# A change to a kernel

A Trainium2 kernel in raw Bass for eight cores. Each change is traced through the code before it is run; then its result is given, and at the end why.

## The reference

~~~python
import jax, jax.numpy as jnp
from jax import lax
import numpy as np
D_MODEL = 1024
BATCH = 8
SEQ = 4096
DEPTH = 1
HEAD_DIM = 128
HEADS_PER_GROUP = 4
DILATED_GROUPS = ((128, 1), (512, 4), (2048, 16))
N_GROUPS = 3
N_ATTN_HEADS = N_GROUPS * HEADS_PER_GROUP
ATTN_WIDTH = N_ATTN_HEADS * HEAD_DIM
ATTN_OUT_WIDTH = HEADS_PER_GROUP * HEAD_DIM
BLOCK = 128
CONV_WIDTH = D_MODEL
CONV_K = 3
D_FF = 4 * D_MODEL
N_MOD = 6
IN_COLS = 3 * ATTN_WIDTH + 3 * CONV_WIDTH + 2 * D_MODEL
EPS = 1e-6
NEG_INF = -1e30
kernel_name = "hybrid_dilated_attn_shortconv_gated_block"
def rmsnorm(x, g):
    xf = x.astype(jnp.float32)
    y = xf * lax.rsqrt(jnp.mean(xf * xf, axis=-1, keepdims=True) + EPS)
    return (y * g.astype(jnp.float32)).astype(x.dtype)
def alibi_slopes(n):
    return 2.0 ** (-8.0 * jnp.arange(1, n + 1, dtype=jnp.float32) / n)
def dilated_window_attention(q, k, v, window, dilation, slopes):
    B, S, H, E = q.shape
    n_win = window // dilation
    span = dilation * BLOCK
    s_pad = -(-S // span) * span
    L = s_pad // dilation
    nb = L // BLOCK
    def to_blocks(t):
        t = jnp.pad(t, ((0, 0), (0, s_pad - S), (0, 0), (0, 0)))
        t = t.reshape(B, L, dilation, H, E).transpose(0, 2, 1, 3, 4)
        return t.reshape(B, dilation, nb, BLOCK, H, E)
    def with_prev(t):
        prev = jnp.concatenate([jnp.zeros_like(t[:, :, :1]), t[:, :, :-1]], axis=2)
        return jnp.concatenate([prev, t], axis=3)
    qb = to_blocks(q)
    kw = with_prev(to_blocks(k))
    vw = with_prev(to_blocks(v))
    scores = jnp.einsum('brnqhe,brnkhe->brnhqk', qb, kw,
                        preferred_element_type=jnp.float32) * (E ** -0.5)
    qi = jnp.arange(BLOCK)[:, None]
    kj = jnp.arange(2 * BLOCK)[None, :]
    delta = BLOCK + qi - kj
    in_window = (delta >= 0) & (delta <= n_win)
    has_key = (jnp.arange(nb)[:, None, None] > 0) | (kj[None] >= BLOCK)
    mask = in_window[None] & has_key
    bias = -slopes[:, None, None] * (delta * dilation).astype(jnp.float32)
    scores = jnp.where(mask[:, None], scores + bias, NEG_INF)
    m = jnp.max(scores, axis=-1, keepdims=True)
    p = jnp.exp(scores - m)
    denom = jnp.sum(p, axis=-1, keepdims=True)
    o = jnp.einsum('brnhqk,brnkhe->brnqhe', p, vw.astype(jnp.float32))
    o = o / jnp.swapaxes(denom, 3, 4)
    lse = (m + jnp.log(denom))[..., 0]
    o = o.reshape(B, dilation, L, H, E).transpose(0, 2, 1, 3, 4).reshape(B, s_pad, H, E)[:, :S]
    lse = lse.transpose(0, 1, 2, 4, 3).reshape(B, dilation, L, H)
    lse = lse.transpose(0, 2, 1, 3).reshape(B, s_pad, H)[:, :S]
    return o, lse
def causal_short_conv(u, w):
    return lax.conv_general_dilated(
        u, w[:, None, :].astype(u.dtype), window_strides=(1,), padding=[(CONV_K - 1, 0)],
        dimension_numbers=('NWC', 'WIO', 'NWC'), feature_group_count=u.shape[-1])
def setup_inputs(seed: int = 0) -> dict:
    key = jax.random.key(seed)
    ks = jax.random.split(key, 16)
    f32 = jnp.float32
    nrm = lambda k, shape, s: jax.random.normal(k, shape, f32) * s
    return {
        "x": jax.random.normal(ks[0], (BATCH, SEQ, D_MODEL), f32),
        "c": jax.random.normal(ks[1], (BATCH, D_MODEL), f32),
        "w_ada": nrm(ks[2], (DEPTH, D_MODEL, N_MOD * D_MODEL), D_MODEL ** -0.5),
        "b_ada": nrm(ks[3], (DEPTH, N_MOD * D_MODEL), 0.01),
        "g_norm_mix": 1.0 + nrm(ks[4], (DEPTH, D_MODEL), 0.02),
        "w_in": nrm(ks[5], (DEPTH, D_MODEL, IN_COLS), D_MODEL ** -0.5),
        "b_gate": nrm(ks[6], (DEPTH, 2 * D_MODEL), 0.01),
        "conv_w": nrm(ks[7], (DEPTH, CONV_K, CONV_WIDTH), CONV_K ** -0.5),
        "w_branch_attn": nrm(ks[8], (DEPTH, ATTN_OUT_WIDTH, D_MODEL), ATTN_OUT_WIDTH ** -0.5),
        "w_branch_conv": nrm(ks[9], (DEPTH, CONV_WIDTH, D_MODEL), CONV_WIDTH ** -0.5),
        "w_out": nrm(ks[10], (DEPTH, D_MODEL, D_MODEL), D_MODEL ** -0.5),
        "g_norm_mlp": 1.0 + nrm(ks[11], (DEPTH, D_MODEL), 0.02),
        "w_mlp_in": nrm(ks[12], (DEPTH, D_MODEL, D_FF), D_MODEL ** -0.5),
        "w_mlp_out": nrm(ks[13], (DEPTH, D_FF, D_MODEL), D_FF ** -0.5),
        "g_norm_final": 1.0 + nrm(ks[14], (D_MODEL,), 0.02),
    }
def reference(x, c, w_ada, b_ada, g_norm_mix, w_in, b_gate, conv_w, w_branch_attn,
              w_branch_conv, w_out, g_norm_mlp, w_mlp_in, w_mlp_out, g_norm_final):
    B, S, D = x.shape
    slopes = alibi_slopes(N_ATTN_HEADS)
    widths = [ATTN_WIDTH] * 3 + [CONV_WIDTH] * 3 + [D_MODEL]
    split_pts = [int(s) for s in np.cumsum(widths)]
    c_act = jax.nn.silu(c)
    for l in range(DEPTH):
        mod = (c_act @ w_ada[l] + b_ada[l])[:, None, :]
        shift1, scale1, gate1, shift2, scale2, gate2 = jnp.split(mod, N_MOD, axis=-1)
        h = rmsnorm(x, g_norm_mix[l]) * (1.0 + scale1) + shift1
        proj = h @ w_in[l]
        q, k, v, cb, cc, cx, g_a, g_b = jnp.split(proj, split_pts, axis=-1)
        q = q.reshape(B, S, N_ATTN_HEADS, HEAD_DIM)
        k = k.reshape(B, S, N_ATTN_HEADS, HEAD_DIM)
        v = v.reshape(B, S, N_ATTN_HEADS, HEAD_DIM)
        outs, lses = [], []
        for gi, (window, dilation) in enumerate(DILATED_GROUPS):
            hs = slice(gi * HEADS_PER_GROUP, (gi + 1) * HEADS_PER_GROUP)
            o_g, lse_g = dilated_window_attention(q[:, :, hs], k[:, :, hs], v[:, :, hs],
                                                  window, dilation, slopes[hs])
            outs.append(o_g)
            lses.append(lse_g)
        w_grp = jax.nn.softmax(jnp.stack(lses), axis=0)
        o_attn = jnp.einsum('gbsh,gbshe->bshe', w_grp, jnp.stack(outs))
        y_attn = o_attn.reshape(B, S, ATTN_OUT_WIDTH).astype(x.dtype) @ w_branch_attn[l]
        u = causal_short_conv(cc * cx, conv_w[l])
        y_conv = (cb * u) @ w_branch_conv[l]
        ba, bb = jnp.split(b_gate[l], 2)
        merged = jax.nn.sigmoid(g_a + ba) * y_attn + jax.nn.sigmoid(g_b + bb) * y_conv
        x = x + gate1 * (merged @ w_out[l])
        h2 = rmsnorm(x, g_norm_mlp[l]) * (1.0 + scale2) + shift2
        x = x + gate2 * (jnp.square(jax.nn.relu(h2 @ w_mlp_in[l])) @ w_mlp_out[l])
    return rmsnorm(x, g_norm_final)
~~~

## The kernel

This version passes the check below. Parts that the changes do not touch are left out, as marked.

~~~python
import numpy as np
import concourse.bass as bass
import concourse.mybir as mybir
from concourse.alu_op_type import AluOpType as ALU
from concourse.bass_utils import run_bass_kernel_spmd
F32 = mybir.dt.float32
BF16 = mybir.dt.bfloat16
AF = mybir.ActivationFunctionType
D = 1024
S = 4096
NT = S // 128
KC = D // 128
DFF = 4096
IN_COLS = 9728
EPS = 1e-6
DIL = (1, 4, 16)
N_HEADS = 12
ENGS = ('pe', 'act', 'dve', 'pool', 'sp')
QSEMS = {'sp': 24, 'pool': 8, 'act': 8}
NEG = -30000.0
ROWB = 207 * 1024
CELL = 64
class Op:
    __slots__ = ('eng', 'fn', 'deps', 'is_dma', 'signal', 'rank', 'sem', 'cnt', 'prev', 'idx')
class Prog:
    def __init__(self):
        self.ops = {e: [] for e in ENGS}
        self.last = {}
        self.users = {}
        self.seen = {}
# ... lines 31 to 56 left out
    def add(self, eng, fn, reads=(), writes=(), rk=(), wk=(), is_dma=False, extra=()):
        op = Op()
        op.eng = eng
        op.fn = fn
        op.is_dma = is_dma
        op.signal = False
        op.rank = 0
        op.sem = None
        op.cnt = 0
        op.prev = None
        op.idx = len(self.ops[eng])
        rc = set(rk)
        for a in reads:
            rc.update(self.cells(a))
        wc = set(wk)
        for a in writes:
            wc.update(self.cells(a))
        deps = {}
        def dep(o):
            if o.is_dma:
                deps[id(o)] = o
            else:
                have = deps.get(o.eng)
                if have is None or have.idx < o.idx:
                    deps[o.eng] = o
        for c in rc | wc:
            w = self.last.get(c)
            if w is not None:
                dep(w)
        for c in wc:
            u = self.users.get(c)
            if u:
                for o in u.values():
                    dep(o)
                self.users[c] = {}
            self.last[c] = op
        me = id(op) if is_dma else eng
        for c in rc - wc:
            u = self.users.get(c)
            if u is None:
                u = self.users[c] = {}
            u[me] = op
        for o in extra:
            dep(o)
        op.deps = list(deps.values())
        self.ops[eng].append(op)
        return op
    def emit(self, nc):
# ... lines 105 to 116 left out
        psem = {e: nc.alloc_semaphore('prog_' + e) for e in ('pe', 'act', 'dve', 'pool')}
        for q in ENGS:
# ... lines 119 to 121 left out
            sems = [nc.alloc_semaphore('dma_%s_%d' % (q, i)) for i in range(n_s)]
            recent = [None] * n_s
            n = 0
            for op in self.ops[q]:
                if op.is_dma:
                    i = n % n_s
                    op.sem = sems[i]
                    op.prev = recent[i]
                    op.cnt = (recent[i].cnt if recent[i] is not None else 0) + 16
                    recent[i] = op
                    n += 1
        prog = self
        def emit_eng(e, E):
            known = {}
            def need(waits, d, pec):
                if d.is_dma:
                    key, val = d.sem, d.cnt
                else:
                    if d.eng == 'pe' and pec:
                        return
                    key, val = psem[d.eng], d.rank
                    assert val > 0
                k = id(key)
                if k not in waits or waits[k][1] < val:
                    waits[k] = (key, val)
            for op in prog.ops[e]:
                waits = {}
                pec = (e == 'pe' and not op.is_dma)
                for d in op.deps:
                    need(waits, d, pec)
                if op.is_dma and op.prev is not None:
                    need(waits, op.prev, False)
                for k, (sem, val) in waits.items():
                    if known.get(k, 0) >= val:
                        continue
                    E.wait_ge(sem, val)
                    known[k] = val
                if op.fn is None:
                    continue
                ins = op.fn(E)
                if op.is_dma:
                    ins.then_inc(op.sem, 16)
                elif op.signal:
                    ins.then_inc(psem[e], 1)
        with nc.Block() as block:
            @block.tensor
            def _(E):
                emit_eng('pe', E)
            @block.scalar
            def _(E):
                emit_eng('act', E)
            @block.vector
            def _(E):
                emit_eng('dve', E)
            @block.gpsimd
            def _(E):
                emit_eng('pool', E)
            @block.sync
            def _(E):
                emit_eng('sp', E)
class Builder:
    def __init__(self):
        nc = self.nc = bass.Bass('TRN2', target_bir_lowering=False)
        self.P = Prog()
        self.big = nc.alloc_sbuf_tensor('big', [128, ROWB // 4], F32)
        self.ps = [nc.alloc_psum_tensor('ps%d' % b, [128, 512], F32) for b in range(8)]
        self.stores = []
        self.bank = 0
    def din(self, name, shape, dt=F32):
        return self.nc.dram_tensor(name, list(shape), dt, kind='ExternalInput').ap()
    def dint(self, name, shape, dt):
        return self.nc.dram_tensor(name, list(shape), dt, kind='Internal').ap()
    def f32(self, kb, n, parts=128):
        o = int(kb * 1024)
        assert o % 64 == 0 and o + 4 * n <= ROWB, (kb, n)
        return self.big[0:parts, o // 4: o // 4 + n]
    def bf16(self, kb, n, parts=128):
        o = int(kb * 1024)
        assert o % 64 == 0 and o + 2 * n <= ROWB, (kb, n)
        return self.big[0:parts, o // 4: o // 4 + n // 2].bitcast(BF16)
    def psf(self, b):
        return self.ps[b][:, :]
    def psb(self, b):
        return self.ps[b][:, :].bitcast(BF16)
    def next_bank(self):
        b = self.bank % 8
        self.bank += 1
        return b
    def mm(self, out, lhsT, rhs, start, stop):
        return self.P.add('pe', lambda E: E.matmul(out, lhsT=lhsT, rhs=rhs, start=start, stop=stop),
                          reads=[lhsT, rhs], writes=[out])
    def tr(self, out, in_, identity):
        return self.P.add('pe', lambda E: E.transpose(out=out, in_=in_, identity=identity),
                          reads=[in_, identity], writes=[out])
    def act(self, out, in_, func, bias=None, scale=None, accum=None):
        kw = {}
        rd = [in_]
        wr = [out]
        if bias is not None:
            kw['bias'] = bias
            rd.append(bias)
        if scale is not None:
            kw['scale'] = scale
            if not isinstance(scale, float):
                rd.append(scale)
        if accum is not None:
            kw['accum_out'] = accum
            wr.append(accum)
        return self.P.add('act', lambda E: E.activation(out=out, in_=in_, func=func, **kw), reads=rd, writes=wr)
    def tt(self, eng, out, a, b, op):
        return self.P.add(eng, lambda E: E.tensor_tensor(out=out, in0=a, in1=b, op=op), reads=[a, b], writes=[out])
    def ts(self, eng, out, a, s1, s2, op0, op1=None):
        rd = [a] + [s for s in (s1, s2) if s is not None and not isinstance(s, float)]
        kw = {} if op1 is None else {'op1': op1}
        return self.P.add(eng, lambda E: E.tensor_scalar(out=out, in0=a, scalar1=s1, scalar2=s2, op0=op0, **kw),
                          reads=rd, writes=[out])
    def stt(self, eng, out, a, s, b, op0, op1):
        rd = [a, b] + ([] if isinstance(s, float) else [s])
        return self.P.add(eng, lambda E: E.scalar_tensor_tensor(out=out, in0=a, scalar=s, in1=b, op0=op0, op1=op1),
                          reads=rd, writes=[out])
    def cp(self, eng, out, a):
        return self.P.add(eng, lambda E: E.tensor_copy(out=out, in_=a), reads=[a], writes=[out])
    def memset(self, eng, out, v):
        return self.P.add(eng, lambda E: E.memset(out, v), writes=[out])
    def dma(self, q, out, in_, rk=(), wk=(), store=False, after=()):
        o = self.P.add(q, lambda E: E.dma_start(out=out, in_=in_), reads=[in_], writes=[out], rk=rk, wk=wk,
                       is_dma=True, extra=after)
        if store:
            self.stores.append(o)
        return o
def front(B, io, C):
    P = B.P
    hT, idb, ones32, modc, onesc = C['hT'], C['idb'], C['ones32'], C['modc'], C['ones32'][:, 0:1]
    ring = [B.f32(68.5 + 8 * i, 2048) for i in range(3)]
    half_ring = [B.f32(k + 4 * i, 1024) for k, m in ((68.5, 6), (108.5, 4)) for i in range(m)]
    accm = B.f32(92.5, 2048)
    wv = [B.bf16(100.5 + 8 * i, 8 * 512).rearrange('p (k n) -> p k n', k=8) for i in range(3)]
    xt = [B.f32(k, D) for k in (124.5, 128.5, 140.5, 144.5, 156.5, 160.5)]
    xn = [B.bf16(172.5 + 2 * i, D) for i in range(4)]
    junk = B.bf16(180.5, D)
    vst = [B.bf16(194.5 + 4 * i, 2048).rearrange('p (j i e) -> p j i e', j=4, i=4) for i in range(3)]
    vlast = [B.bf16(k, 2048).rearrange('p (j i e) -> p j i e', j=4, i=4) for k in (124.5, 128.5, 172.5)]
    id32 = B.f32(206.5, 128)
    n = {'v': 0, 'g': 0}
    def load_x(t):
        if t < 8:
            for i in range(4):
                r = t * 512 + i * 128
                B.dma('sp', xt[(t * 4 + i) % 6], io['x'][r:r + 128, :])
    B.dma('sp', C['c_sb'], io['ccol'])
    B.dma('sp', id32, io['ident'])
    load_x(0)
    def ada_load(p, k):
        B.dma('sp', ring[(p * 8 + k) % 3], io['wa2'][p - 1, k])
    def ada(p, k):
        w, c = ring[(p * 8 + k) % 3], C['cact'][:, k:k + 1]
        if k == 0:
            return B.ts('dve', accm, w, c, None, ALU.mult)
        return B.stt('dve', accm, w, c, accm, ALU.mult, ALU.add)
    def ada_half(h, k):
        B.dma('sp', half_ring[(h * 8 + k) % 10], io['wa1'][h, k])
    def sum_half(h, k):
        hs = slice(h * 1024, (h + 1) * 1024)
        w, c = half_ring[(h * 8 + k) % 10], C['cact'][:, k:k + 1]
        if k == 0:
            return B.ts('dve', accm[:, hs], w, c, None, ALU.mult)
# ... lines 288 to 300 left out
    def stats(t):
        st = C['stat'][t]
        tiles = [xt[(t * 4 + i) % 6] for i in range(4)]
        for i in range(4):
            o = B.act(junk, tiles[i], AF.Square, accum=st[:, i:i + 1])
        B.ts('dve', st[:, 0:4], st[:, 0:4], 1.0 / D, EPS, ALU.mult, ALU.add)
        B.act(st[:, 4:8], st[:, 0:4], AF.Sqrt)
        P.add('dve', lambda E: E.reciprocal(out=st[:, 8:12], in_=st[:, 4:8]), reads=[st[:, 4:8]],
              writes=[st[:, 8:12]])
        for i in range(4):
            B.ts('dve', xn[i], tiles[i], st[:, 8 + i:9 + i], None, ALU.mult)
        return o
    def flip(t, kp):
        b = B.next_bank()
        for kk in range(2):
            k = kp * 2 + kk
            for i in range(4):
                c0 = kk * 512 + i * 128
                B.tr(B.psb(b)[:, c0:c0 + 128], xn[i][:, k * 128:(k + 1) * 128], idb)
        if t == 0:
            B.act(hT[:, t, kp * 2:kp * 2 + 2, :], B.psb(b).rearrange('p (k t) -> p k t', k=2), AF.Copy)
            return
        for kk in range(2):
            k = kp * 2 + kk
            B.act(hT[:, t, k, :], B.psb(b)[:, kk * 512:(kk + 1) * 512], AF.Identity,
                  bias=modc[:, 8 + k:9 + k], scale=modc[:, k:k + 1])
    stats(0)
    for kp in range(4):
        flip(0, kp)
    direct = (2, 5, 7)
    pm = B.psf(B.next_bank())
    def columns(q0, w, rhs):
        for c in range(8):
            B.mm(pm[:, q0 + c:q0 + c + 1], w[:, c * 128:(c + 1) * 128], rhs, True, True)
    for q, (h, k) in enumerate(pieces):
        dst, bias = (modc[:, 8:16], C['bcol'][:, 0:8]) if h == 0 else (modc[:, 0:8], C['bcol'][:, 8:16])
        if k in direct:
# ... lines 338 to 341 left out
            if k == 7:
                B.tt('dve', dst, pm[:, h * 32 + 8:h * 32 + 16], bias, ALU.add)
                for c0 in (h * 32 + 16, h * 32, h * 32 + 24):
                    B.tt('dve', dst, pm[:, c0:c0 + 8], dst, ALU.add)
        else:
            o = sum_half(h, k)
        if q + 10 < 16:
            ada_half(*pieces[q + 10])
        if q == 8:
            C['load_w'](0, after=[o])
            B.dma('pool', wv[0], io['wv'][0], after=[o])
    load_x(1)
    B.stt('dve', modc[:, 0:8], modc[:, 0:8], 1.0, C['gcol'][:, 0:8], ALU.add, ALU.mult)
    for k in range(8):
        B.ts('dve', hT[:, 0, k, :], hT[:, 0, k, :], modc[:, k:k + 1], modc[:, 8 + k:9 + k], ALU.mult, ALU.add)
    def gate_bias(v, col0):
        m0 = 16 if v == 0 else 40
        for k in range(8):
            blk = accm[:, col0 + k * 128:col0 + (k + 1) * 128]
            B.stt('dve', blk, idb, C['bcol'][:, m0 + k:m0 + k + 1], blk, ALU.mult, ALU.add)
    def gate_rows(v, col0, bank):
        for half in range(2):
# ... lines 364 to 368 left out
    def sums(col0, bank):
        b = bank()
        for k in range(8):
            B.mm(B.psf(b)[:, k:k + 1], accm[:, col0 + k * 128:col0 + (k + 1) * 128], onesc, True, True)
        return B.psf(b)[:, 0:8]
    def late_piece(q):
        p, k = 1 + q // 8, q % 8
        def piece(bank):
            ada(p, k)
            if q + 3 < 16:
                ada_load(1 + (q + 3) // 8, (q + 3) % 8)
            if k == 7:
                gate_bias(p - 1, 0 if p == 1 else 1024)
        return piece
    def end_1(bank):
        gate_rows(0, 0, bank)
        B.tt('dve', modc[:, 24:32], sums(1024, bank), C['bcol'][:, 24:32], ALU.add)
    def end_2(bank):
        gate_rows(1, 1024, bank)
# ... lines 388 to 391 left out
    def value(t, g, i):
        b = C['fill_bank']() if t == 7 and g else B.next_bank()
        at = slice(i * 128, (i + 1) * 128) if g == 0 else slice(i, 512, 4)
        for k in range(8):
            B.mm(B.psf(b), hT[:, t, k, at], wv[g][:, k, :], k == 0, k == 7)
        s = vlast[g] if t == 7 else vst[n['g'] % 3]
        src = B.psf(b).rearrange('p (j e) -> p j e', j=4)
        n['v'] += 1
        if n['v'] % 2:
            B.cp('dve', s[:, :, i, :], src)
        else:
            B.act(s[:, :, i, :], src, AF.Copy)
        if i < 3:
            return
        n['g'] += 1
        if g < 2:
            dst = io['vd'][4 * g:4 * g + 4, :, 4 * t:4 * t + 4, :].rearrange('j p i e -> p j (i e)')
            B.dma('sp', dst, s.rearrange('p j i e -> p j (i e)'), wk=[('vd', g, t)])
            return
        for a in range(4):
            c = t // 4 * 16 + a * 4
            dst = io['vd'][8:12, t % 4 * 32:t % 4 * 32 + 32, c:c + 4, :].rearrange('j p i e -> p j (i e)')
            B.dma('sp', dst, s[a:128:4].rearrange('p j i e -> p j (i e)'), wk=[('vd', 2, t, a)])
    work = [(0, -1), (0, 0), (1, -1), (1, 0), (0, 1), (1, 1), (0, 2), (1, 2)]
    work += [(t, g) for t in range(2, 8) for g in range(-1, 3)]
    for t, g in work:
        if g < 0:
            for u in C['qk'](0, t):
                u(B.next_bank)
            if t >= 2:
                B.dma('sp', io['hTd'][t], hT[:, t], wk=[('hTd', t)])
            if t == 2:
                C['load_bias'](0)
                C['load_bias'](1)
            if t == 3:
                C['load_w'](1, after=[P.ops['pe'][-1]])
            if t == 0:
                o = stats(1)
                load_x(2)
                for p in (1, 2):
                    B.dma('pool', wv[p], io['wv'][p], after=[o])
            continue
        for i in range(4):
            value(t, g, i)
            if t >= 1 and g == 1 and i == 0 and t < 7:
                stats(t + 1)
                load_x(t + 2)
            if t >= 1 and g == 2 and t < 7:
                flip(t + 1, i)
            if t >= 1 and (g == 0 and i == 1 or t % 2 == 0 and g == 1 and i == 2):
                late.pop(0)(B.next_bank)
        if g == 0:
            C['load_v0'](t)
        if t == 0 and g == 0:
            for kp in range(4):
                flip(1, kp)
            for q in range(3):
                ada_load(1, q)
        if t == 7 and g == 1:
            C['scores'](0)
            C['scores'](1)
class Attention:
    def __init__(self, B, io, C):
        self.B, self.io, self.C = B, io, C
        self.acc = B.f32(100.5, 2 * S).rearrange('p (c t) -> p c t', c=2)
        self.q = [B.bf16(132.5, S), B.bf16(140.5, S)]
        self.k = [B.bf16(148.5, S), B.bf16(156.5, S)]
        self.v = [B.bf16(164.5 + 8 * i, S).rearrange('p (b e) -> p b e', b=32) for i in range(2)]
        self.w = [B.bf16(182.5 + 4 * i, 8 * 256).rearrange('p (k m n) -> p k m n', k=8, m=2) for i in range(2)]
        self.bias = [B.f32(190.5 + 2 * i, 512) for i in range(2)]
        self.sb = [B.f32(194.5 + 2 * i, 512) for i in range(3)]
        self.p = [B.bf16(200.5 + i, 512) for i in range(3)]
        self.psum = [B.bf16(205.5 + i / 2, 256).rearrange('p (b q) -> p b q', b=2) for i in range(3)]
        self.heads = [(j, g) for j in range(4) for g in (0, 2, 1)]
        self.fill = 0
        self.sums, self.inv = [], []
# ... lines 468 to 470 left out
    def load_w(self, hi, after=()):
# ... lines 472 to 476 left out
    def load_v0(self, t):
        self.B.dma('sp', self.v[0][:, 4 * t:4 * t + 4, :], self.io['vd'][0][:, 4 * t:4 * t + 4, :], rk=[('vd', 0, t)])
    def load_v(self, hi):
        j, g = self.heads[hi]
        rk = [('vd', g, t) for t in range(8)] if g < 2 else [('vd', 2, t, a) for t in range(8) for a in range(4)]
        self.B.dma('sp', self.v[hi % 2], self.io['vd'][4 * g + j], rk=rk)
    def qk(self, hi, t, kdve=lambda t: False):
        B = self.B
# ... lines 485 to 507 left out
    def scores(self, step):
        B = self.B
# ... lines 510 to 527 left out
    def pv(self, step):
        B = self.B
# ... lines 530 to 550 left out
        st = r + d * 128 * m
# ... lines 552 to 557 left out
    def finalize(self):
        B = self.B
# ... lines 560 to 569 left out
    def run(self, last_fill, load_next):
# ... lines 571 to 573 left out
        for step in range(192):
# ... lines 575 to 584 left out
            if step == 0 or (pm == 14 and hi < 11):
                H = 1 if step == 0 else hi + 2
# ... lines 587 to 613 left out
class Tail:
    def __init__(self, B, io, C):
        self.B, self.io, self.C = B, io, C
        self.wc = [B.bf16(k, 8 * 384).rearrange('p (k m n) -> p k m n', k=8, m=3) for k in (180.5, 20.5, 26.5)]
        self.hc = [B.bf16(4.5 + 8 * i, 8 * 512).rearrange('p (k t) -> p k t', k=8) for i in range(2)]
        self.yT = B.bf16(40.5, 8 * 512).rearrange('p (k t) -> p k t', k=8)
        self.ccs = [B.f32(k, 512) for k in (48.5, 203.5)]
        self.ub = [B.f32(50.5 + 2 * i, 512) for i in range(2)]
        self.tb = [B.f32(60.5 + 2 * i, 512) for i in range(2)]
        self.z = [B.f32(54.5 + 2.0625 * i, 514) for i in range(2)]
        g0 = (132.5, 148.5, 164.5)
        self.wg = [B.bf16(k, 28 * 128).rearrange('p (k n) -> p k n', k=28) for k in g0]
        self.wo = B.bf16(100.5, 8 * D).rearrange('p (k n) -> p k n', k=8)
        self.mrg = B.bf16(116.5, 8 * 512).rearrange('p (k t) -> p k t', k=8)
        self.h2s = B.bf16(124.5, 8 * 512).rearrange('p (k t) -> p k t', k=8)
        self.xt = [B.f32(k, D) for k in (139.5, 143.5, 155.5, 159.5)]
        self.xn = [B.bf16(171.5 + 2 * i, D) for i in range(4)]
        self.sa = [B.f32(32.5 + 2 * i, 512) for i in range(2)]
        self.sb = [B.f32(186.5 + 2 * i, 512) for i in range(2)]
        self.tm = [B.f32(36.5 + 2 * i, 512) for i in range(2)]
        self.g1b = B.f32(190.5, D)
        self.junk = B.bf16(196.5, D)
        at = (58.625, 20.5, 48.5, 4.5, 12.5, 40.5, 28.5, 180.5)
        self.w1 = [B.bf16(k, 8 * 512).rearrange('p (k n) -> p k n', k=8) for k in at]
        at = (100.5, 108.5, 116.5, 124.5, 132.5, 140.5, 148.5, 156.5)
        self.w2 = [B.bf16(k, 4 * D).rearrange('p (a n) -> p a n', a=4) for k in at]
        self.fT = B.bf16(68.5, 32 * 512).rearrange('p (j t) -> p j t', j=32)
        self.h2 = [B.bf16(k, 8 * 512).rearrange('p (k t) -> p k t', k=8) for k in (199.0, 164.5)]
        self.xo = [B.f32(172.5 + 4 * i, D) for i in range(2)]
        self.gfb = B.f32(36.5, D)
        self.g2b = B.f32(190.5, D)
        self.rl = [B.f32(k, 512) for k in (56.5, 188.5)]
        self.n = {'conv': 0, 'gate': 0, 'tm': 0, 'st': 0, 'rl': 0, 'cl': 0, 'gl': 0, 'cast': 4}
        self.carry = C['carry']
    def load_conv(self):
        i = self.n['cl']
        if i >= 64:
            return
        self.n['cl'] += 1
        self.B.dma('sp', self.wc[i % 3], self.io['wcb'][i % 8], rk=[('wcb', i % 8)])
    def load_gate(self):
        i = self.n['gl']
        if i >= 64:
            return
        self.n['gl'] += 1
        self.B.dma('sp', self.wg[i % 3], self.io['wgb'][i % 8], rk=[('wgb', i % 8)])
    def load_h(self, t):
        if 2 <= t < 8:
            self.B.dma('sp', self.hc[t % 2], self.io['hTd'][t], rk=[('hTd', t)])
    def load_x(self, t, i):
        r = t * 512 + i * 128
        self.B.dma('sp', self.xt[i], self.io['x'][r:r + 128, :])
    def cast_next(self):
        k = self.n['cast']
        if k < 8:
            self.n['cast'] += 1
            self.B.dma('pool', self.io['w2b'][k], self.io['w2'][k], wk=[('w2b', k)])
    def load_w1(self, j):
        self.B.dma('pool', self.w1[j], self.io['w1'][j])
    def load_w2(self, j):
        self.B.dma('sp', self.w2[j], self.io['w2b'][j], rk=[('w2b', j)])
    def conv_units(self, t):
        B, C = self.B, self.C
# ... lines 677 to 725 left out
    def gate(self, t, f):
        B, C = self.B, self.C
        w = self.wg[self.n['gate'] % 3]
        s = self.n['gate'] % 2
        self.n['gate'] += 1
        h = self.hc[t % 2]
        ts = slice(t * 512, (t + 1) * 512)
        for k0, bias, dst in ((12, C['bgate'][:, f:f + 1], self.sa[s]), (20, C['bgate'][:, 8 + f:9 + f], self.sb[s])):
            b = B.next_bank()
            for k in range(8):
                B.mm(B.psf(b), w[:, k0 + k, :], h[:, k, :], k == 0, k == 7)
            B.act(dst, B.psf(b), AF.Sigmoid, bias=bias)
        b = B.next_bank()
        for k in range(4):
            B.mm(B.psf(b), w[:, k, :], C['oT'][:, k, ts], k == 0, k == 3)
        B.tt('dve', self.tm[s], B.psf(b), self.sa[s], ALU.mult)
        b = B.next_bank()
        for k in range(8):
            B.mm(B.psf(b), w[:, 4 + k, :], self.yT[:, k, :], k == 0, k == 7)
        B.tt('dve', self.sb[s], B.psf(b), self.sb[s], ALU.mult)
        B.tt('pool', self.mrg[:, f, :], self.tm[s], self.sb[s], ALU.add)
        self.load_gate()
    def square(self, src, col):
        self.B.act(self.junk, src, AF.Square, accum=col)
    def rstd(self, st, n):
        B = self.B
        B.ts('dve', st[:, 0:n], st[:, 0:n], 1.0 / D, EPS, ALU.mult, ALU.add)
        B.act(st[:, 4:4 + n], st[:, 0:n], AF.Sqrt)
        B.P.add('dve', lambda E: E.reciprocal(out=st[:, 8:8 + n], in_=st[:, 4:4 + n]),
                reads=[st[:, 4:4 + n]], writes=[st[:, 8:8 + n]])
        return st[:, 8:8 + n]
    def next_stat(self):
        st = self.C['stat'][self.n['st'] % 32]
        self.n['st'] += 1
        return st
    def out(self, t, i):
        B = self.B
        x = self.xt[i]
        for half in range(2):
            hs = slice(half * 512, (half + 1) * 512)
            b = B.next_bank()
            for f in range(8):
                B.mm(B.psf(b), self.mrg[:, f, i * 128:(i + 1) * 128], self.wo[:, f, hs], f == 0, f == 7)
            tm = self.tm[self.n['tm'] % 2]
            self.n['tm'] += 1
            B.tt('dve', tm, B.psf(b), self.g1b[:, hs], ALU.mult)
            B.tt('dve', x[:, hs], tm, x[:, hs], ALU.add)
        r = t * 512 + i * 128
        B.dma('sp', self.io['x1s'][r:r + 128, :], x, wk=[('x1s', t, i)])
        if i == 0:
            self.sums = self.next_stat()
        self.square(x, self.sums[:, i:i + 1])
        if i == 3:
            rs = self.rstd(self.sums, 4)
            for n in range(4):
                B.ts('dve', self.xn[n], self.xt[n], rs[:, n:n + 1], None, ALU.mult)
    def flip(self, t):
        B, C = self.B, self.C
        for kp in range(4):
            b = B.next_bank()
            for kk in range(2):
                k = kp * 2 + kk
                for i in range(4):
                    c0 = kk * 512 + i * 128
                    B.tr(B.psb(b)[:, c0:c0 + 128], self.xn[i][:, k * 128:(k + 1) * 128], C['idb'])
            for kk in range(2):
                k = kp * 2 + kk
                B.act(self.h2s[:, k, :], B.psb(b)[:, kk * 512:(kk + 1) * 512], AF.Identity,
                      bias=C['modc'][:, 24 + k:25 + k], scale=C['modc'][:, 16 + k:17 + k])
        B.dma('sp', self.io['h2d'][t], self.h2s, wk=[('h2d', t)])
    def load_h2(self, t):
        if t < 8:
            self.B.dma('sp', self.h2[t % 2], self.io['h2d'][t], rk=[('h2d', t)])
    def mlp_in(self, t, j):
        B = self.B
        b = B.next_bank()
        for k in range(8):
            B.mm(B.psf(b), self.w1[j // 4][:, k, (j % 4) * 128:(j % 4 + 1) * 128], self.h2[t % 2][:, k, :],
                 k == 0, k == 7)
        rl = self.rl[self.n['rl'] % 2]
        self.n['rl'] += 1
        B.act(rl, B.psf(b), AF.Relu)
        B.tt('dve', self.fT[:, j, :], B.psf(b), rl, ALU.mult)
# ... lines 809 to 812 left out
    def mlp_out(self, t, i):
        B = self.B
        q = t * 4 + i
        x = self.xo[q % 2]
        st = self.next_stat()
        parts = ((0, 512), (512, 512)) if q < 31 else ((0, 512), (512, 256), (768, 256))
        for n, (c0, w) in enumerate(parts):
            hs = slice(c0, c0 + w)
            b = B.next_bank()
            for j in range(32):
                B.mm(B.psf(b)[:, 0:w], self.fT[:, j, i * 128:(i + 1) * 128], self.w2[j // 4][:, j % 4, hs],
                     j == 0, j == 31)
            tm = self.rl[self.n['rl'] % 2][:, 0:w]
            self.n['rl'] += 1
            B.tt('dve', tm, B.psf(b)[:, 0:w], self.g2b[:, hs], ALU.mult)
            B.tt('dve', x[:, hs], tm, x[:, hs], ALU.add)
            if q == 31:
                B.act(self.junk[:, 0:w], x[:, hs], AF.Square, accum=st[:, n:n + 1])
                if n == 0:
                    B.tt('pool', x[:, hs], x[:, hs], self.gfb[:, hs], ALU.mult)
                if n == 1:
                    B.tt('dve', st[:, 0:1], st[:, 0:1], st[:, 1:2], ALU.add)
                    B.ts('dve', st[:, 0:1], st[:, 0:1], 1.0 / D, EPS, ALU.mult, ALU.add)
        if q < 31:
            self.square(x, st[:, 0:1])
            rs = self.rstd(st, 1)
            B.stt('dve', x, x, rs, self.gfb, ALU.mult, ALU.mult)
            B.dma('sp', self.io['out'][q * 128:(q + 1) * 128, :], x, store=True)
        else:
            B.ts('dve', st[:, 3:4], st[:, 2:3], 1.0 / D, st[:, 0:1], ALU.mult, ALU.add)
            B.act(st[:, 4:5], st[:, 3:4], AF.Sqrt)
            rs = st[:, 8:9]
            B.P.add('dve', lambda E: E.reciprocal(out=rs, in_=st[:, 4:5]), reads=[st[:, 4:5]], writes=[rs])
            for n in range(2):
                hs = slice(n * 512, (n + 1) * 512)
                if n == 0:
                    B.act(x[:, hs], x[:, hs], AF.Copy, scale=rs)
                else:
                    B.stt('dve', x[:, hs], x[:, hs], rs, self.gfb[:, hs], ALU.mult, ALU.mult)
                B.dma('sp', self.io['out'][q * 128:(q + 1) * 128, hs], x[:, hs], store=True)
        self.load_xo(q + 2)
# ... lines 854 to 857 left out
    def run(self):
        B, io = self.B, self.io
# ... lines 860 to 864 left out
        for t in range(1, 8):
            for q, u in enumerate(self.conv_units(t)):
                u(B.next_bank)
                if q % 6 == 2:
                    self.load_x(t - 1, q // 6)
            if t == 7:
                self.load_h2(0)
            for i in range(4):
                self.out(t - 1, i)
            if t < 7:
                self.load_h(t + 1)
            for f in range(8):
                self.gate(t, f)
                if f == 1:
                    self.flip(t - 1)
                if f == 3 and t < 6:
                    self.cast_next()
                elif f == 3 and t == 6:
                    self.load_w1(0)
                elif t == 7 and f in (0, 3, 6):
                    self.load_w1(f // 3 + 1)
                if t == 7 and f >= 4:
                    self.load_x(7, f - 4)
        for j in (4, 5, 6, 7):
            self.load_w1(j)
        for j in range(4):
            self.mlp_in(0, j)
        for i in range(4):
            self.out(7, i)
        for j in range(4, 8):
            self.mlp_in(0, j)
        self.flip(7)
        for j in range(8):
            self.load_w2(j)
        B.dma('sp', self.g2b, io['gbd'][1], rk=[('gbd', 1, 0), ('gbd', 1, 1)])
        B.dma('sp', self.gfb, io['gvec'][0:1, :].partition_broadcast(128))
        self.load_xo(0)
        self.load_xo(1)
        for j in range(8, 32):
            self.mlp_in(0, j)
        for t in range(8):
            self.load_h2(t + 1)
            if t:
                for j in range(32):
                    self.mlp_in(t, j)
            for i in range(4):
                self.mlp_out(t, i)
def build_program():
    B = Builder()
    io = {}
    for name, shape in (('x', [S, D]), ('ccol', [128, 8]), ('wa1', [2, 8, 128, D]), ('wa2', [2, 8, 128, 2 * D]),
                        ('gvec', [1, D]), ('bcol', [128, 48]), ('gcol', [128, 24]), ('bgate', [128, 16]),
                        ('convw', [128, 24]), ('wqk', [12, 128, 8, 2, 128]), ('wv', [3, 128, 8, 512]),
                        ('wcv', [8, 128, 8, 3, 128]), ('wgt', [8, 128, 28, 128]), ('wo', [128, 8, D]),
                        ('w1', [8, 128, 8, 512]), ('w2', [8, 128, 4, D]), ('abias', [N_HEADS, 128, 512]),
                        ('ident', [128, 128])):
        io[name] = B.din(name, shape)
    io['out'] = B.nc.dram_tensor('out', [S, D], F32, kind='ExternalOutput').ap()
    for name, shape, dt in (('x1s', [S, D], F32), ('gbd', [2, 128, D], F32), ('w2b', [8, 128, 4, D], BF16), ('vd', [12, 128, 32, 128], BF16), ('hTd', [8, 128, 8, 512], BF16),
                            ('h2d', [8, 128, 8, 512], BF16), ('wcb', [8, 128, 8, 3, 128], BF16),
                            ('wgb', [8, 128, 28, 128], BF16)):
        io[name] = B.dint(name, shape, dt)
    C = {}
    C['idb'] = B.bf16(0, 128)
    C['onesb'] = B.bf16(0.25, 128)
    C['ones32'] = B.f32(0.5, 128)
    C['modc'] = B.f32(1, 32)
    C['bgate'] = B.f32(1.125, 16)
    C['convw'] = B.f32(1.1875, 24)
# ... lines 934 to 942 left out
    pre = []
    def cast(out, in_, wk):
        pre.append(lambda: B.dma('pool', out, in_, wk=wk))
    for c in range(8):
# ... lines 947 to 972 left out
        prev = np.where(dprev <= 128, -c * dprev, NEG)
# ... lines 974 to 979 left out
def make_in_maps(inputs, cores):
# ... lines 981 to 985 left out
    def rows(w):
        return w.reshape(w.shape[0] // 128, 128, w.shape[1]).transpose(1, 0, 2)
    def cut(w, n):
        return [w[:, i:i + n] for i in range(0, w.shape[1], n)]
    q, k, v, cb, cc, cx, ga, gb = np.split(w_in, [1536, 3072, 4608, 5632, 6656, 7680, 8704], axis=1)
# ... lines 991 to 1018 left out
_CACHE = {}
# ... lines 1020 to 1028 left out
~~~

## The check

Each version is built for the chip and then run in the instruction-level simulator with its race detector on. The run must end, and the outputs must be finite and agree with the reference within bounds. A version can fail by a data race, a semaphore race, a deadlock, NaN or inf, wrong values, a read of memory that it has not written, or a refusal by the build. The simulator fills memory that was never written with NaN and refuses most reads of bytes that still belong to an earlier tile.

## Change 1, to the kernel above

~~~diff
--- before.py
+++ after.py
@@ -179,6 +179,10 @@
             @block.sync
             def _(E):
                 emit_eng('sp', E)
+def cut(a, n, m):
+    return a.rearrange('p (n m d) -> p n m d', n=n, m=m)
+def spread(a, n, m):
+    return a.rearrange('p (n m d) -> p m n d', n=n, m=m)
 class Builder:
     def __init__(self):
         nc = self.nc = bass.Bass('TRN2', target_bir_lowering=False)
@@ -213,6 +217,8 @@
     def tr(self, out, in_, identity):
         return self.P.add('pe', lambda E: E.transpose(out=out, in_=in_, identity=identity),
                           reads=[in_, identity], writes=[out])
+    def blocks(self, out, in_):
+        return self.P.add('dve', lambda E: E.transpose(out=out, in_=in_), reads=[in_], writes=[out])
     def act(self, out, in_, func, bias=None, scale=None, accum=None):
         kw = {}
         rd = [in_]
@@ -252,7 +258,8 @@
 def front(B, io, C):
     P = B.P
     hT, idb, ones32, modc, onesc = C['hT'], C['idb'], C['ones32'], C['modc'], C['ones32'][:, 0:1]
-    ring = [B.f32(68.5 + 8 * i, 2048) for i in range(3)]
+    ring = [B.f32(68.5 + 8 * i, 2048) for i in range(2)]
+    raw = B.bf16(84.5, 16 * 256).rearrange('p (a n) -> p a n', a=16)
     half_ring = [B.f32(k + 4 * i, 1024) for k, m in ((68.5, 6), (108.5, 4)) for i in range(m)]
     accm = B.f32(92.5, 2048)
     wv = [B.bf16(100.5 + 8 * i, 8 * 512).rearrange('p (k n) -> p k n', k=8) for i in range(3)]
@@ -263,18 +270,19 @@
     vlast = [B.bf16(k, 2048).rearrange('p (j i e) -> p j i e', j=4, i=4) for k in (124.5, 128.5, 172.5)]
     id32 = B.f32(206.5, 128)
     n = {'v': 0, 'g': 0}
-    def load_x(t):
-        if t < 8:
-            for i in range(4):
-                r = t * 512 + i * 128
-                B.dma('sp', xt[(t * 4 + i) % 6], io['x'][r:r + 128, :])
+    def load_tile(q):
+        if q < 32:
+            B.dma('sp', xt[q % 6], io['x'][q * 128:(q + 1) * 128, :])
+    def load_x(q0, n):
+        for q in range(q0, q0 + n):
+            load_tile(q)
     B.dma('sp', C['c_sb'], io['ccol'])
     B.dma('sp', id32, io['ident'])
-    load_x(0)
+    load_x(0, 4)
     def ada_load(p, k):
-        B.dma('sp', ring[(p * 8 + k) % 3], io['wa2'][p - 1, k])
+        B.dma('sp', ring[(p * 8 + k) % 2], io['wa2'][p - 1, k])
     def ada(p, k):
-        w, c = ring[(p * 8 + k) % 3], C['cact'][:, k:k + 1]
+        w, c = ring[(p * 8 + k) % 2], C['cact'][:, k:k + 1]
         if k == 0:
             return B.ts('dve', accm, w, c, None, ALU.mult)
         return B.stt('dve', accm, w, c, accm, ALU.mult, ALU.add)
@@ -307,9 +315,23 @@
         B.act(st[:, 4:8], st[:, 0:4], AF.Sqrt)
         P.add('dve', lambda E: E.reciprocal(out=st[:, 8:12], in_=st[:, 4:8]), reads=[st[:, 4:8]],
               writes=[st[:, 8:12]])
-        for i in range(4):
-            B.ts('dve', xn[i], tiles[i], st[:, 8 + i:9 + i], None, ALU.mult)
+        if t < 2:
+            for i in range(4):
+                B.ts('dve', xn[i], tiles[i], st[:, 8 + i:9 + i], None, ALU.mult)
         return o
+    def turn(t, i):
+        a, y = xn[i % 2], xn[2 + i % 2]
+        B.ts('dve', spread(a, 4, 8), cut(xt[(t * 4 + i) % 6], 8, 4), C['stat'][t][:, 8 + i:9 + i], None, ALU.mult)
+        B.blocks(y, a)
+        B.dma('sp', io['xnd'][t][i * 128:(i + 1) * 128], y, wk=[('xnd', t, i)])
+        load_tile(t * 4 + i + 6)
+        if i == 3:
+            src = io['xnd'][t].rearrange('(a d) (q n) -> q d a n', a=16, q=4)
+            for q in range(4):
+                B.dma('sp', raw[q * 32:q * 32 + 32], src[q], rk=[('xnd', t, i) for i in range(4)])
+    def shift(t, k):
+        B.act(hT[:, t, k, :].rearrange('p (a t) -> p a t', a=16), raw[:, :, k * 32:k * 32 + 32], AF.Identity,
+              bias=modc[:, 8 + k:9 + k], scale=modc[:, k:k + 1])
     def flip(t, kp):
         b = B.next_bank()
         for kk in range(2):
@@ -350,7 +372,7 @@
         if q == 8:
             C['load_w'](0, after=[o])
             B.dma('pool', wv[0], io['wv'][0], after=[o])
-    load_x(1)
+    load_x(4, 4)
     B.stt('dve', modc[:, 0:8], modc[:, 0:8], 1.0, C['gcol'][:, 0:8], ALU.add, ALU.mult)
     for k in range(8):
         B.ts('dve', hT[:, 0, k, :], hT[:, 0, k, :], modc[:, k:k + 1], modc[:, 8 + k:9 + k], ALU.mult, ALU.add)
@@ -375,8 +397,8 @@
         p, k = 1 + q // 8, q % 8
         def piece(bank):
             ada(p, k)
-            if q + 3 < 16:
-                ada_load(1 + (q + 3) // 8, (q + 3) % 8)
+            if q + 2 < 16:
+                ada_load(1 + (q + 2) // 8, (q + 2) % 8)
             if k == 7:
                 gate_bias(p - 1, 0 if p == 1 else 1024)
         return piece
@@ -425,19 +447,23 @@
                 C['load_bias'](1)
             if t == 3:
                 C['load_w'](1, after=[P.ops['pe'][-1]])
+            if t >= 2 and t < 7:
+                stats(t + 1)
             if t == 0:
                 o = stats(1)
-                load_x(2)
+                load_x(8, 6)
                 for p in (1, 2):
                     B.dma('pool', wv[p], io['wv'][p], after=[o])
             continue
         for i in range(4):
             value(t, g, i)
-            if t >= 1 and g == 1 and i == 0 and t < 7:
-                stats(t + 1)
-                load_x(t + 2)
+            if t == 0 and g == 1 and i == 0:
+                stats(2)
+            if t >= 1 and g == (1 if t == 1 else 0) and t < 7:
+                turn(t + 1, i)
             if t >= 1 and g == 2 and t < 7:
-                flip(t + 1, i)
+                shift(t + 1, 2 * i)
+                shift(t + 1, 2 * i + 1)
             if t >= 1 and (g == 0 and i == 1 or t % 2 == 0 and g == 1 and i == 2):
                 late.pop(0)(B.next_bank)
         if g == 0:
@@ -445,7 +471,7 @@
         if t == 0 and g == 0:
             for kp in range(4):
                 flip(1, kp)
-            for q in range(3):
+            for q in range(2):
                 ada_load(1, q)
         if t == 7 and g == 1:
             C['scores'](0)
@@ -625,7 +651,8 @@
         self.wg = [B.bf16(k, 28 * 128).rearrange('p (k n) -> p k n', k=28) for k in g0]
         self.wo = B.bf16(100.5, 8 * D).rearrange('p (k n) -> p k n', k=8)
         self.mrg = B.bf16(116.5, 8 * 512).rearrange('p (k t) -> p k t', k=8)
-        self.h2s = B.bf16(124.5, 8 * 512).rearrange('p (k t) -> p k t', k=8)
+        self.h2s = [B.bf16(124.5 + 2 * i, D) for i in range(4)]
+        self.raw = [B.bf16(k, 8 * 256).rearrange('p (a n) -> p a n', a=8) for k in (180.5, 194.5)]
         self.xt = [B.f32(k, D) for k in (139.5, 143.5, 155.5, 159.5)]
         self.xn = [B.bf16(171.5 + 2 * i, D) for i in range(4)]
         self.sa = [B.f32(32.5 + 2 * i, 512) for i in range(2)]
@@ -778,24 +805,23 @@
         if i == 3:
             rs = self.rstd(self.sums, 4)
             for n in range(4):
-                B.ts('dve', self.xn[n], self.xt[n], rs[:, n:n + 1], None, ALU.mult)
-    def flip(self, t):
-        B, C = self.B, self.C
-        for kp in range(4):
-            b = B.next_bank()
-            for kk in range(2):
-                k = kp * 2 + kk
-                for i in range(4):
-                    c0 = kk * 512 + i * 128
-                    B.tr(B.psb(b)[:, c0:c0 + 128], self.xn[i][:, k * 128:(k + 1) * 128], C['idb'])
-            for kk in range(2):
-                k = kp * 2 + kk
-                B.act(self.h2s[:, k, :], B.psb(b)[:, kk * 512:(kk + 1) * 512], AF.Identity,
-                      bias=C['modc'][:, 24 + k:25 + k], scale=C['modc'][:, 16 + k:17 + k])
-        B.dma('sp', self.io['h2d'][t], self.h2s, wk=[('h2d', t)])
-    def load_h2(self, t):
+                B.ts('dve', spread(self.xn[n], 4, 8), cut(self.xt[n], 8, 4), rs[:, n:n + 1], None, ALU.mult)
+    def turn(self, t, i):
+        B = self.B
+        B.blocks(self.h2s[i], self.xn[i])
+        B.dma('sp', self.io['h2d'][t][i * 128:(i + 1) * 128], self.h2s[i], wk=[('h2d', t, i)])
+    def load_h2(self, t, half):
         if t < 8:
-            self.B.dma('sp', self.h2[t % 2], self.io['h2d'][t], rk=[('h2d', t)])
+            src = self.io['h2d'][t].rearrange('(a d) (q n) -> q d a n', a=16, q=4)
+            for q in range(4):
+                self.B.dma('sp', self.raw[t > 0][q * 32:q * 32 + 32], src[q][:, half * 8:half * 8 + 8],
+                           rk=[('h2d', t, i) for i in range(half * 2, half * 2 + 2)])
+    def shift(self, t, half, k):
+        C = self.C
+        if t < 8:
+            dst = self.h2[t % 2][:, k, half * 256:half * 256 + 256].rearrange('p (a t) -> p a t', a=8)
+            self.B.act(dst, self.raw[t > 0][:, :, k * 32:k * 32 + 32], AF.Identity,
+                       bias=C['modc'][:, 24 + k:25 + k], scale=C['modc'][:, 16 + k:17 + k])
     def mlp_in(self, t, j):
         B = self.B
         b = B.next_bank()
@@ -868,7 +894,7 @@
                 if q % 6 == 2:
                     self.load_x(t - 1, q // 6)
             if t == 7:
-                self.load_h2(0)
+                self.load_h2(0, 0)
             for i in range(4):
                 self.out(t - 1, i)
             if t < 7:
@@ -876,7 +902,13 @@
             for f in range(8):
                 self.gate(t, f)
                 if f == 1:
-                    self.flip(t - 1)
+                    for i in range(4):
+                        self.turn(t - 1, i)
+                if t == 7:
+                    for k in range(2 * (f % 4), 2 * (f % 4) + 2):
+                        self.shift(0, f // 4, k)
+                    if f == 3:
+                        self.load_h2(0, 1)
                 if f == 3 and t < 6:
                     self.cast_next()
                 elif f == 3 and t == 6:
@@ -893,7 +925,8 @@
             self.out(7, i)
         for j in range(4, 8):
             self.mlp_in(0, j)
-        self.flip(7)
+        for i in range(4):
+            self.turn(7, i)
         for j in range(8):
             self.load_w2(j)
         B.dma('sp', self.g2b, io['gbd'][1], rk=[('gbd', 1, 0), ('gbd', 1, 1)])
@@ -903,12 +936,15 @@
         for j in range(8, 32):
             self.mlp_in(0, j)
         for t in range(8):
-            self.load_h2(t + 1)
             if t:
                 for j in range(32):
                     self.mlp_in(t, j)
             for i in range(4):
+                if i % 2 == 0:
+                    self.load_h2(t + 1, i // 2)
                 self.mlp_out(t, i)
+                for k in range(4 * (i % 2), 4 * (i % 2) + 4):
+                    self.shift(t + 1, i // 2, k)
 def build_program():
     B = Builder()
     io = {}
@@ -920,8 +956,8 @@
                         ('ident', [128, 128])):
         io[name] = B.din(name, shape)
     io['out'] = B.nc.dram_tensor('out', [S, D], F32, kind='ExternalOutput').ap()
-    for name, shape, dt in (('x1s', [S, D], F32), ('gbd', [2, 128, D], F32), ('w2b', [8, 128, 4, D], BF16), ('vd', [12, 128, 32, 128], BF16), ('hTd', [8, 128, 8, 512], BF16),
-                            ('h2d', [8, 128, 8, 512], BF16), ('wcb', [8, 128, 8, 3, 128], BF16),
+    for name, shape, dt in (('x1s', [S, D], F32), ('gbd', [2, 128, D], F32), ('w2b', [8, 128, 4, D], BF16), ('vd', [12, 128, 32, 128], BF16), ('hTd', [8, 128, 8, 512], BF16), ('xnd', [8, 512, D], BF16),
+                            ('h2d', [8, 512, D], BF16), ('wcb', [8, 128, 8, 3, 128], BF16),
                             ('wgb', [8, 128, 28, 128], BF16)):
         io[name] = B.dint(name, shape, dt)
     C = {}
~~~

### Trace

1. Hunks in the diff's order.
 - `cut` and `spread`: two views of 1024 columns.
 - `blocks`: a DVE transpose.
 - `front`: `ring` drops to two slots. `raw` is new at 84.5 KiB, 16*256 bf16. `load_x` becomes per-tile. The ada stride goes from 3 to 2. `stats` writes `xn` only for t<2. `turn` and `shift` replace `flip` for t>=2, through DRAM `xnd`. The work loop is rescheduled.
 - `Tail.__init__`: `h2s` becomes four 2 KiB pieces at 124.5. `raw` is two buffers at 180.5 and 194.5.
 - `Tail`: `flip` becomes `turn`; `load_h2` gains a half; `shift` is new.
 - `Tail.run`: load, turn and shift calls are placed. `h2d` changes shape and `xnd` is declared.

2. Does the index arithmetic give a full transpose? Column c = k*128+q*32+d of x is visited by `cut` as (k,q,d). `spread` with n=4, m=8 places it at q*256+k*32+d. Both views have shape [128,8,4,32], three free dims. `blocks` transposes each 32x32 block, so y[32A+d, q*256+k*32+s] holds token 32A+s, feature k*128+q*32+d. The source `'(a d) (q n) -> q d a n'` puts row a*32+d, columns q*256+n, on partition q*32+d. So raw[p, a, k*32+s] is feature k*128+p of token a*32+s. `shift` reads `raw[:, :, k*32:k*32+32]` into (a t) of `hT[:, t, k, :]`. The layout is right.

3. Is the DVE transpose legal? The operand is 128 partitions by 1024 bf16, SBUF to SBUF. The Trainium skill's VectorE page on the three transpose paths says the DVE transposes 32x32 blocks independently and lands in SBUF, which is exactly the use here. Both dims divide by 32. Nothing contradicts it.

4. Do the x slots hold the right tiles? `load_x(0,4)` fills slots 0-3. `load_x(4,4)` puts tiles 4-7 in slots 4,5,0,1, after stats(0) has read them. `load_x(8,6)` puts tiles 8-13 in slots 2,3,4,5,0,1, after stats(1). stats(2), at (0,1), reads 8-11. turn(2,i) reads tile 8+i, then loads 14+i into the same slot. stats(3), at (2,-1), reads 12-15: 12 and 13 are present, and 14 and 15 come from turn(2,0..1). The last trip, stats(7), reads 28-31; turn(5) loaded 26-29 and turn(6) loaded 30 and 31, and `if q < 32` stops the rest. Every tile is loaded before it is read.

5. Is `xn` reused too early? flip(1,kp), at (0,0), reads what stats(1) wrote. turn(2) comes at (1,1), later in `work`. stats(2) does not touch `xn`, because of `if t < 2`. `add` records the PE users and the DVE write waits for them. This closes.

6. Does the two-slot ring match? Pieces 0 and 1 are loaded by `for q in range(2)`. Piece q consumes slot q%2, then loads q+2 into that slot; q=13 loads 15 and q=14 loads none. `ring` spans 68.5-84.5 and `raw` 84.5-92.5, directly below `accm` at 92.5. `half_ring` shares those bytes earlier, and that reuse is recorded as WAR in `add`. Whether an omitted line names `ring[2]` cannot be seen.

7. Are the DRAM round trips ordered? Stores carry `wk=[('xnd', t, i)]` and all four loads carry the four keys in `rk`, so SP waits on each store's DMA semaphore before it issues a load. A full wait of 16 per DMA is what the skill's DMA page asks for. Each shift depends on the raw writers: if `cells` (omitted) ignores partitions, the four DMAs chain one after another; if not, all four are named. Either way the reads are ordered.

8. Tail at t=0: `raw[0]` at 180.5 is 8*256*2 = 4096 bytes, so 180.5-184.5. It shares bytes with `wc[0]` (conv_units(7) precedes the load) and `w1[7]` (loaded after the t==7 loop). Half 0 is shifted during f=0..3 and half 1 is loaded after the shifts of f=3, then shifted during f=4..7. `h2[0]` at 199.0 ends at 207.0, exactly the limit of `ROWB`. Between those loads and shifts, gate writes 32.5-40.5, 186.5-190.5 and `mrg`, and turn(6,i) writes `h2s`. None of these touch raw[0].

9. Tail at t>0: `self.raw[t > 0]` picks the buffer at 194.5, which spans 194.5-198.5. Which other Tail buffers are there? `g1b` and `g2b` end at 194.5. `self.junk = B.bf16(196.5, D)` is 1024*2 = 2048 bytes: 196.5-198.5. So `junk` lies exactly on the upper half of raw[1], blocks a=4..7.

10. Is junk written while raw[1] is live? First trip, t=0, i=0: `self.load_h2(t + 1, i // 2)` fills raw[1] with tokens 0-255 of tile 1. Then `self.mlp_out(t, i)` with q=0<31 runs `self.square(x, st[:, 0:1])`, which is `self.B.act(self.junk, src, AF.Square, accum=col)`. Its elementwise output x*x goes to 196.5-198.5. Then `self.shift(t + 1, i // 2, k)` for k=0..3 reads `self.raw[1][:, :, k*32:...]`, a=4..7 included. At i=1 nothing reloads; square writes junk again, then k=4..7 are shifted. At i=2 half 1 meets the same sequence. Middle trip t=3 and last useful trip t=6 (q=24..27, all <31) repeat it.

11. Does anything save the data? `add` makes the square wait for the four DMAs (WAW) and makes the shift depend on the square as last writer. The accesses are therefore ordered and no race is reported, but the bytes are squares. Tokens 128-255 and 384-511 of each tile 1..7 get h2 = x² * scale + shift, with feature and token layout lost. `self.junk` is not altered by the diff, and both addresses are printed.

12. Is the result finite? Squares of modest activations fit bf16. The MLP output is then added to `xo` and normalised, giving finite but wrong rows: 256 of 512 tokens in seven of eight tiles, far beyond rounding.

13. Weighing. The front path, slots, ring and DRAM ordering hold on the printed lines. The overlap of `raw[1]` and `junk` occurs on every schedule and is already ordered by the tracker, so it shows neither as a race nor as an unwritten read. The forecast is wrong values, with a small reserve for an omitted line or a build rule met earlier.

Verdict before the run: it gives wrong values (chance of passing: 4 in 100).

### Result

The version produced NaN or inf.

~~~text
NonfiniteError: big has 2077 nonfinite elements, 12.677001953125%
~~~

## Trying a fix

Steps 9 to 11 found it. The 2077 elements are 12.677% of 16384, the size of one 128 by 128 `fT` operand. Contrary to step 12, squares feed the next tile through relu squared, so growth likely overflows. The repair needs a disjoint square target; `rl[0]` is dead there.

~~~diff
--- before.py
+++ after.py
@@ -671,4 +671,5 @@
         self.g2b = B.f32(190.5, D)
         self.rl = [B.f32(k, 512) for k in (56.5, 188.5)]
+        self.sq = B.bf16(56.5, D)
         self.n = {'conv': 0, 'gate': 0, 'tm': 0, 'st': 0, 'rl': 0, 'cl': 0, 'gl': 0, 'cast': 4}
         self.carry = C['carry']
@@ -861,5 +862,5 @@
                     B.ts('dve', st[:, 0:1], st[:, 0:1], 1.0 / D, EPS, ALU.mult, ALU.add)
         if q < 31:
-            self.square(x, st[:, 0:1])
+            B.act(self.sq, x, AF.Square, accum=st[:, 0:1])
             rs = self.rstd(st, 1)
             B.stt('dve', x, x, rs, self.gfb, ALU.mult, ALU.mult)
~~~

The 1024 bf16 squares fill exactly 56.5 to 58.5 KiB, after both products in `mlp_out` are consumed, and miss `w1[0]` at 58.625. `add` orders the next use of `rl[0]`. `raw[1]` stays intact; q = 31 still uses `junk`, but no next tile exists then. No new space is taken. The remaining risk is a second fault in the transposed layout or an omitted line, which the early stop hid. A pass is likely. Chance of passing: 87 in 100.

The patched version passed the check.

The pass confirms that moving the square's output off `raw[1]` removes the non-finite values; nothing was run on a chip. It cures the fault and keeps the DVE transposes and both halves. The price is that the square shares bytes with `rl[0]` and is ordered with that slot's users. "q = 31 still uses `junk`" holds, and there no next tile is loaded. Moving `raw[1]` instead would need 4 KiB clear of the MLP buffers. The growth to overflow was read from code, not measured.

## Why change 1 failed

The deciding rule is address arithmetic in a hand-laid map: a tracker that orders every access to shared bytes prevents a race but does not keep the earlier data. A chip would compute the same garbage.

Before the change the load went straight into `self.h2` at 199.0 or 164.5, clear of `junk`, so no scratch output was written over those bytes between the load and its read.

The damage then grows. Tokens 128-255 and 384-511 of the next tile take x² in place of the normalised input. The MLP squares again (`AF.Relu`, then the product into `fT`), so magnitude rises to roughly the fourth power per tile. Channels k=4..7 take squares from i=1 or i=3, the already damaged rows, so the loop feeds itself and can overflow within the seven tiles. The message names no instruction; its size fits a stationary slice of `fT` read in `mlp_out`, where Inf is likely.

The trace in hindsight. Steps 9 to 11 found the overlap with the right bytes and order. Step 12 went wrong: "Squares of modest activations fit bf16." It assumed that every trip starts from modest values and never carried the damage from one tile into the next.

The printed loop shows the feedback. The square at i=1 of tile t reads an x computed from damaged h2, and the shifts k=4..7 hand that x² to tile t+1, whose `fT` squares again. With illustrative sizes (not run), x² near 5 gives x near 25, then x² near 6e2, x near 4e5, x² near 1e11, x near 1e22 and x² near 1e44, above the fp32 and bf16 range. With other starting sizes the product into `fT` is the first to overflow, as the message suggests.

Step 10 ran t=0, 3 and 6 for addresses only; running them for magnitude would have pointed the forecast at Inf. Step 13 inherited the error. The patched version passed with only the target of that square changed.

To carry over. When an overlap puts wrong data into a loop whose output is squared and fed to the next trip, carry the magnitude through the trips before calling the result finite. For a buffer newly placed in a hand-laid memory map, compare its range with every scratch output written between its load and its last read.
